# A change to a kernel

A Trainium2 kernel in raw Bass. Each change is traced through the code before it is run; then its result is given, and at the end why.

## The inputs

From the reference program:

~~~python
D_MODEL = 1024
BATCH = 1
SEQ = 512
DEPTH = 2
GRID_W = 64
CTX_LEN = 256
HEAD_DIM = 64
BLOCK = 128
EPS = 1e-6
ROPE_THETA = 10000.0
NEG_INF = -1e30
A_HEADS = 4
A_KV_HEADS = 2
WINDOW = 128
B_HEADS = 4
B_Q_RANK = 192
B_KV_RANK = 128
B_NOPE = 64
B_ROPE = 32
B_V = 64
C_HEADS = 4
C_QK = 32
C_V = 64
D_HEADS = 4
D_KV_HEADS = 2
N_EXPERTS = 16
CAPACITY_FACTOR = 2
D_EXPERT = 1024
A_COLS = A_HEADS * HEAD_DIM + 2 * A_KV_HEADS * HEAD_DIM
B_COLS = B_Q_RANK + B_KV_RANK + B_ROPE
C_COLS = 4 * C_HEADS * C_QK + C_HEADS * C_V
D_COLS = D_HEADS * HEAD_DIM + 2 * D_KV_HEADS * HEAD_DIM
IN_COLS = A_COLS + B_COLS + C_COLS + D_COLS
COL_SPLITS = (A_COLS, A_COLS + B_COLS, A_COLS + B_COLS + C_COLS)
MIX_WIDTH = A_HEADS * HEAD_DIM + B_HEADS * B_V + C_HEADS * C_V + D_HEADS * HEAD_DIM
kernel_name = "hybrid_parallel_heads_diffusion_block"
_drawn_inputs = setup_inputs
def setup_inputs(seed: int = 0) -> dict:
    key = jax.random.key(seed)
    ks = jax.random.split(key, 24)
    D, L = D_MODEL, DEPTH
    def nrm(i, shape, s):
        return jax.random.normal(ks[i], shape, jnp.float32) * s
    def gain(i, shape):
        return 1.0 + nrm(i, shape, 0.02)
    return {
        "x": nrm(0, (BATCH, SEQ, D), 1.0),
        "c": nrm(1, (BATCH, D), 1.0),
        "ctx": nrm(2, (BATCH, CTX_LEN, D), 1.0),
        "c_ctx": nrm(3, (D,), 1.0),
        "w_mod": nrm(4, (L, D, 6 * D), 0.5 * D ** -0.5),
        "b_mod": nrm(5, (L, 6 * D), 0.02),
        "g_attn": gain(6, (L, D)),
        "g_ffn": gain(7, (L, D)),
        "w_in": nrm(8, (L, D, IN_COLS), D ** -0.5),
        "a_sink": nrm(9, (L, A_HEADS), 0.5),
        "b_q_norm": gain(10, (L, B_Q_RANK)),
        "b_w_uq": nrm(11, (L, B_Q_RANK, B_HEADS * (B_NOPE + B_ROPE)), B_Q_RANK ** -0.5),
        "b_kv_norm": gain(12, (L, B_KV_RANK)),
        "b_w_ukv": nrm(13, (L, B_KV_RANK, B_HEADS * (B_NOPE + B_V)), B_KV_RANK ** -0.5),
        "c_lambda": nrm(14, (L, 4, C_QK), 0.1),
        "c_subln": gain(15, (L, C_V)),
        "d_q_norm": gain(16, (L, HEAD_DIM)),
        "d_k_norm": gain(17, (L, HEAD_DIM)),
        "w_out": nrm(18, (L, MIX_WIDTH, D), MIX_WIDTH ** -0.5),
        "w_router": nrm(19, (L, D, N_EXPERTS), D ** -0.5),
        "w_gate": nrm(20, (L, N_EXPERTS, D, D_EXPERT), D ** -0.5),
        "w_up": nrm(21, (L, N_EXPERTS, D, D_EXPERT), D ** -0.5),
        "w_down": nrm(22, (L, N_EXPERTS, D_EXPERT, D), D_EXPERT ** -0.5),
        "g_final": gain(23, (D,)),
    }
def setup_inputs(seed=0):
    import zlib
    import numpy as np
    out = dict(_drawn_inputs(seed))
    spreads = {}
    factors = {'g_attn': 8.0,
     'g_ffn': 5.832,
     'a_sink': 8.0,
     'b_q_norm': 8.0,
     'b_w_uq': 2.691,
     'b_kv_norm': 8.0,
     'c_lambda': 2.997,
     'c_subln': 8.0,
     'd_q_norm': 8.0,
     'd_k_norm': 8.0,
     'g_final': 2.905}
    for name, (base, spread) in spreads.items():
        noise = np.random.default_rng([zlib.crc32(name.encode()), seed]).standard_normal(out[name].shape)
        drawn = base * np.exp(spread * noise) if base else spread * noise
        out[name] = __import__('jax').numpy.asarray(drawn.astype(out[name].dtype))
    for name, factor in factors.items():
        out[name] = (out[name] * factor).astype(out[name].dtype)
    return out
~~~

## The kernel

This version passes the check below. Parts that the changes do not touch are left out, as marked.

~~~python
import math
from contextlib import ExitStack
import concourse.bass as bass
import numpy as np
from concourse import mybir
f32 = mybir.dt.float32
f32r = mybir.dt.float32r
u32 = mybir.dt.uint32
ALU = mybir.AluOpType
ACT = mybir.ActivationFunctionType
AX = mybir.AxisListType
P = 128
D, L = 1024, 2
KD = D // P
CTX, LAT = 256, 512
TC, TL = CTX // P, LAT // P
TT = TC + TL
NTOK = CTX + LAT
# ... lines 19 to 26 left out
NE, FE = 16, 1024
CAP_L, CAP_C = 2 * LAT // NE, 2 * CTX // NE
QUAD = 4
NQ = NE // QUAD
SECTIONS = [("B", 512, B_QR, 352), ("A", 0, 256, 512), ("C2", 1376, 0, 256), ("D", 1632, 256, 512),
# ... lines 32 to 34 left out
SLOTS = 20
# ... lines 36 to 58 left out
def key_column(t):
    return t % 2 * HALF + t // 2 * P
# ... lines 61 to 71 left out
def attention_plan(tiles):
    n = len(tiles) * SLOTS
    ready = {i * SLOTS + s + LAG: i * TURNS + v for i in range(len(tiles)) for v, s in enumerate(LAST_SLOT)}
    plan, waiting = [], None
    for s in range(n + LAG + 2):
        v = ready.get(s)
        i, at = divmod(s, SLOTS)
        jobs = []
        if at in QT_AT and i + 1 < len(tiles):
            jobs.append(("Q", i + 1, QT_AT.index(at)))
        if i and s < n:
            if at in OT_AT:
                jobs.append(("T", i - 1, OT_AT.index(at)))
            if at in OP_AT:
                jobs.append(("O", i - 1, OP_AT.index(at)))
        mult = None
# ... lines 88 to 96 stand in the diff
    name = SECTIONS[sec][0]
    return name in ("B", "D") or (name in ("A", "C1") and t >= TC)
ACT_DONE = np.cumsum([uses_act(*s) for s in STEPS])
# ... lines 100 to 114 left out
NSTAGE = 12
# ... lines 116 to 121 left out
LAM_AT = (6, 7, 8)
PAIRS = TT // 2
EARLY = {-1: (0, 1), 0: (2,), 1: (3, 4), 2: (5,)}
# ... lines 125 to 131 stand in the diff
                return n
def backbone_program(nc, A, out):
    ctx = ExitStack()
    with ctx:
        def sb(name, cols, dt=f32, rows=P):
            return ctx.enter_context(nc.sbuf_tensor(name, [rows, cols], dt))
        def sem(name):
            return ctx.enter_context(nc.semaphore(name))
        def view(tensor, p0, n, col, *dims):
            w = tensor.shape[1]
            return bass.AP(tensor, p0 * w + col, [[w, n], *[list(d) for d in dims]])
        X = sb("X", TT * D)
# ... lines 144 to 147 left out
        modcol = sb("modcol", L * 96)
        eff = sb("eff", L * 32)
        gtb = sb("gtb", 2 * D)
        rope = sb("rope", 3 * TL * 48)
        gD = sb("gD", L * 384)
        gC = sb("gC", L * 64)
        gcol = sb("gcol", L * 16)
        bgcol = sb("bgcol", L * 3)
# ... lines 156 to 166 stand in the diff
        nb = sb("nb", 2 * SLOTS)
        rs = sb("rs", 2 * SLOTS)
        rr = sb("rr", 2 * SLOTS)
# ... lines 170 to 175 left out
        ar = sb("arena", AR)
# ... lines 177 to 187 left out
        KT, VV, QN = 0, 6144, 10752
        QNW = 1152
        MS1, MS2 = QN + 640, 5 * NTOK
        QN_AT = {"A": 0, "B": 256, "C1": 640, "D": 896}
        QT, WOUT, PB, OS = 17664, 23808, 32000, 22784
        PT = (32000 + 3072, 32000 + 3840, OS + 256)
        RING, SLOT = 0, 2048
        SW = (384, 256)
        NSLOT = (11, 13)
        def places(l):
            at, p = NSLOT[l] * SLOT, {}
            for name, cols in (("XST", KD * SW[l]), ("HID", SW[l] // P * D), ("HIDT", KD * SW[l]), ("XG", SW[l] // P * D),
                               ("STL", 2 * LAT + (CTX if l == 0 else 0))):
                p[name] = at
# ... lines 202 to 220 stand in the diff
        GF = PX + 1024 + P + 96
        vecf = ar[0:L * KD // 2, GF:GF + 256]
        psS = [ctx.enter_context(nc.psum_tensor(f"psS{i}", [P, 1024], f32)) for i in range(2)]
# ... lines 224 to 227 left out
        def bank(b, p0=0, n=P, col=0, w=512):
            t, c = BANKS[b]
            return t[p0:p0 + n, c + col:c + col + w]
        def bankv(b, p0, n, col, *dims):
            t, c = BANKS[b]
            return view(t, p0, n, c + col, *dims)
        s_vec, s_vt = sem("vectors_loaded"), sem("vectors_transposed")
        s_const, s_x, s_bm = sem("consts_loaded"), sem("router_loaded"), sem("bias_loaded")
        s_xt = [sem(f"tokens_loaded{t}") for t in range(PAIRS)]
        s_bm0 = sem("bias_cleared")
        s_mused, s_scm, s_mrow, s_mT, s_mcol = (sem(n) for n in (
            "mod_slots_used", "silu_ready", "mod_row_ready", "mod_transposed", "mod_columns_ready"))
        s_silu = sem("silu_done")
        s_dve = sem("dve_chain")
        s_pin, s_pout = sem("pow_base_ready"), sem("pow_done")
        s_eff = sem("gains_ready")
        s_lamx = sem("lambda_exponents")
        s_fin0 = sem("final_squares")
        s_out = sem("out_stored")
        s_fin = sem("final_ready")
        s_xd = sem("rows_stored")
# ... lines 249 to 256 stand in the diff
        MOD_FILLS = [len(MOD_CHUNKS) // KD if i < KD else 0 for i in range(max(NSLOT))]
        NLOAD = NQ * NSTAGE * QUAD
# ... lines 259 to 265 left out
        PLANS = [attention_plan(list(range(TT))), attention_plan(list(range(TC, TT)))]
        TILES = [list(range(TT)), list(range(TC, TT))]
        NCONST = 4 + 4 * L
        rows = nc.dram_tensor("normed_rows", (NTOK, D), f32).ap()
        FP = [places(l) for l in range(L)]
# ... lines 271 to 275 left out
        def _(sp):
# ... lines 277 to 314 left out
            for l in range(L):
# ... lines 316 to 351 left out
                for j in range(NLOAD):
                    if j >= NSLOT[l]:
                        st, e = divmod(j - NSLOT[l], QUAD)
                        sp.wait_ge(z["done"], groups_done(l, 0, st, 2 if l == 0 else e // 2))
                    q, st, e = j // (NSTAGE * QUAD), j // QUAD % NSTAGE, j % QUAD
                    w, kq, slot = A[("w_gate", "w_up", "w_down")[st // 4]], st % 4, RING + j % NSLOT[l] * SLOT
                    load(ar[:, slot:slot + SLOT].rearrange("p (k n) -> p k n", k=2),
                         w[l, q * QUAD + e, kq * 256:(kq + 1) * 256, :].rearrange("(p k) n -> p k n", k=2), s_w[j % NSLOT[l]])
            sp.wait_ge(Z[L - 1]["ffn_done"], L)
            F = FP[L - 1]
            load(gfin, A["g_final"].partition_broadcast(P), s_x)
            for t in range(TL):
                sp.wait_ge(s_fin, t + 1)
# ... lines 365 to 374 stand in the diff
                nonlocal done
                base = done
                with pool.Fori(0, n) as i:
                    pool.wait_ge(s_pin, i + (base + 1))
                    nc.gpsimd.tensor_tensor(pw[:, 8:16], pw[:, 0:8], pw[:, 16:24], ALU.pow).then_inc(s_pout, 1)
                done += n
# ... lines 381 to 387 stand in the diff
                    if q == 0:
                        pool.wait_ge(z["want"], l + 1)
                    elif q == 1:
                        pool.wait_ge(z["gp"], KD)
                    else:
                        pool.wait_ge(z["ce"], (q - 1) * 2 * len(TILES[l]))
                    for i in range(nx):
                        c = 8 + q if i == 2 else 2 * q + i
                        nc.gpsimd.indirect_dma_start(
                            out=ar[:, F["XG"] + i * D:F["XG"] + (i + 1) * D], out_offset=None, in_=rows,
                            in_offset=bass.IndirectOffsetOnAxis(ap=LIU[:, c:c + 1], axis=0),
                            bounds_check=NTOK - 1).then_inc(z["xg"], 16)
            powers(1)
        @block.tensor
        def _(pe):
            def mm(o, lhsT, rhs, start=True, stop=True):
                return nc.tensor.matmul(o, lhsT, rhs, start=start, stop=stop)
            def tr(o, in_, n=P):
                return nc.tensor.transpose(o, in_, ident[0:n, 0:n])
            def features(a, x):
                return view(ar, 0, P, a + x // 2 * 256 + x % 2, (2, P))
# ... lines 409 to 443 left out
            for l in range(L):
                z = Z[l]
                def gates(sec, sent, banks, which=range(4)):
                    for n in which:
                        s, jj = n // 2, n % 2
                        j = 2 * (sec % 2) + jj
                        mm(bank(banks[n]), view(ident, 0, P, 32 * j + s, (0, P)),
                           modrow[:, l * 1536 + sec // 2 * 512:l * 1536 + sec // 2 * 512 + 512]).then_inc(z[sent], 1)
# ... lines 452 to 466 left out
                tiles, mj = TILES[l], 0
                def job(kind, i, r):
# ... lines 469 to 476 stand in the diff
                        a = qn + QN_AT[("A", "B", "D", "C1")[r]]
                        if r == 1:
                            for h in range(4):
                                last = tr(bank(b, 0, 96, h * P, P), ar[:, a + 96 * h:a + 96 * h + 96])
                        else:
                            for c in range(2):
                                tr(bank(b, col=c * P, w=P), ar[:, a + c * P:a + c * P + P])
                                last = swapped(b, (2 + c) * P, a + c * P)
                    elif kind == "T":
                        pe.wait_ge(z["Cn"], i + 1)
                        for c in range(2):
                            a = OS + c * P
                            last = tr(bank(b, col=c * P, w=P), ar[:, a:a + P])
                    else:
                        if i == 0 and r == 0:
                            pe.wait_ge(z["wo"], 80 * (l + 1))
                        pe.wait_ge(z["Og"], 4 * (i + 1))
                        for k in range(KD):
                            a = WOUT + k * D + r * 512
                            last = mm(bank(b), ar[:, qn + k * P:qn + (k + 1) * P], ar[:, a:a + 512], k == 0, k == KD - 1)
                    last.then_inc(z["mj"], 1)
                    mj += 1
# ... lines 499 to 576 left out
                        last.then_inc(z["kpe"], 1)
                pe.wait_ge(z["pact"], int(ACT_DONE[-1]))
# ... lines 579 to 585 stand in the diff
                            pe.wait_ge(z["me"], jobs_through(PLANS[l], ("Q", i, 3)) if i else len(Q_PLACE))
                        if s >= 2:
                            pe.wait_ge(z["P"], s - 1)
                        for side, ks in enumerate(parity(tiles[i], slot)):
# ... lines 590 to 598 stand in the diff
                        elif s == 1:
                            pe.wait_ge(z["gtev"], 4 * l + 1)
# ... lines 601 to 606 stand in the diff
                        pe.wait_ge(z["mixed"], v + 1)
                        if 8 <= u < 12:
                            s0 -= 1
# ... lines 610 to 615 stand in the diff
                        last.then_inc(z["T"], 1)
                    if pv is not None:
                        i, u = divmod(pv, TURNS)
                        pe.wait_ge(z["PTa"], pv + 1)
                        pe.wait_ge(z["PTd"], pv + 1)
                        kt = [k for k, _ in places_of(tiles[i], LAST_SLOT[u])]
                        if pv >= 4 and (u % 4 == 0 if 8 <= u < 12 else u % 4 == 1):
                            pe.wait_ge(z["Og"], i * 4 + u // 4)
                        if 8 <= u < 12:
# ... lines 625 to 627 left out
                            last.then_inc(z["O"], 1)
                        elif u % 2:
                            for n, k in enumerate(kt):
                                for h in range(2):
                                    a, b = PT[(pv - 1 + h) % 3] + n * P, VV + k * 768 + VCOL[u] + 64 * h
                                    last = mm(psO[64 * h:64 * h + 64, u % 4 // 2 * P:(u % 4 // 2 + 1) * P], ar[:, b:b + 64],
                                              ar[:, a:a + P], n == 0, n == len(kt) - 1)
# ... lines 635 to 679 stand in the diff
                wc = l == 0
                W = SW[l]
# ... lines 682 to 688 left out
                def turn_tokens(q, x):
                    b = x if q == 0 else 6 + x % 2
                    if q:
# ... lines 692 to 698 stand in the diff
                    if b >= 6:
                        free[b] = (z["gd"], 4 * l + x // 2 + 1) if q == 0 and x % 2 else (z["ge"], x // 2 + 1 if q == 0 else KD * q - 4 + x + 1)
                def turn_hidden(q, g):
                    pe.wait_ge(z["prod"], q * NX + g + 1)
                    for b in range(2):
                        take(6 + b)
                        for c in range(4):
                            last = tr(bank(6 + b, col=c * P, w=P), features(F["HID"] + g * D, 4 * b + c))
# ... lines 707 to 713 stand in the diff
                        take(b)
                        groups = [2] if t < TC else [0, 1]
# ... lines 716 to 724 left out
                        last.then_inc(z["cp"], 1)
# ... lines 726 to 776 left out
                pe.sem_inc(z["ffn_done"], 1)
        @block.scalar
        def _(act):
            def a_(o, i, f=ACT.Copy, **kw):
                return nc.scalar.activation(o, i, f, **kw)
# ... lines 782 to 802 left out
            for l in range(L):
# ... lines 804 to 806 left out
                def job(kind, i, r):
                    nonlocal mj
                    t = tiles[i]
                    mj += 1
                    if kind == "O":
                        return
                    if kind == "Q" and i == 0 and r == 0:
                        act.wait_ge(z["proj"], NSTEP)
                    act.wait_ge(z["mj"], mj)
                    b = (7, 6, 5, 7)[r] if kind == "Q" and i == 0 else 7
                    qt = QT + i % 2 * QTILES * P
                    if kind == "T":
                        a = QN + t * QNW + 4 * P
                        last = a_(ar[:, a:a + 256], bank(b, w=256))
                    elif r == 1:
                        last = a_(ar[0:96, qt + 4 * P:qt + 8 * P], bank(b, 0, 96, 0, 512))
                    else:
                        last = a_(ar[:, qt + Q_PLACE[r] * P:qt + (Q_PLACE[r] + 4) * P], bank(b))
                    last.then_inc(z["me"], 1)
# ... lines 826 to 929 left out
                def squares(i):
                    act.wait_ge(z["me"], jobs_through(PLANS[l], ("O", i, 1)))
# ... lines 932 to 938 stand in the diff
                        if v >= 3:
                            act.wait_ge(z["O"], v - 2)
                        w = min(len(keys_of(tiles[i], LAST_SLOT[u])), 4) * P
                        a = PT[v % 3]
                        a_(ar[:, a:a + w], psT[:, 0:w]).then_inc(z["PTa"], 1)
                    if s is not None:
                        i, slot = divmod(s, SLOTS)
                        par = i % 2 * SLOTS + slot
                        act.wait_ge(z["nb"], s + 1)
                        if s >= 4:
                            i4, s4 = divmod(s - 4, SLOTS)
                            u4 = next(u for u, x in enumerate(LAST_SLOT) if x >= s4)
                            act.wait_ge(z["T"], i4 * TURNS + u4 + 1)
                        n = half_width(tiles[i], slot)
                        a = PB + s % 4 * NTOK
                        if slot < 4:
                            a_(esk[:, i % 2 * 4 + slot:i % 2 * 4 + slot + 1], sink[:, l * 8 + slot:l * 8 + slot + 1], ACT.Exp,
                               bias=nb[:, par:par + 1])
                        a_(view(ar, 0, P, a, (n, 2), (1, n)), view(psS[s % 2], 0, P, 0, (512, 2), (1, n)), ACT.Exp, bias=nb[:, par:par + 1], scale=SCALE[slot],
# ... lines 958 to 988 stand in the diff
                def modulated(x, b):
                    a = F["XST"] + x * W
                    k = l * 32 + 16 + x
                    m = l * 96 + 48 + x
                    if wc:
                        a_(ar[:, a + 256:a + 384], bank(b, col=256, w=P), ACT.Identity, scale=eff[:, k + 8:k + 9],
                           bias=modcol[:, m + 8:m + 9])
                    a_(ar[:, a:a + 256], bank(b, w=256), ACT.Identity, scale=eff[:, k:k + 1],
                       bias=modcol[:, m:m + 1]).then_inc(z["ge"], 1)
                for x in range(0, KD, 2):
                    act.wait_ge(z["gp"], x + 1)
# ... lines 1000 to 1018 left out
                done = Z[l + 1]["sq"] if l < L - 1 else s_fin0
                for n, t in enumerate(tl):
# ... lines 1021 to 1025 left out
                    a_(ar[:, j:j + D], X[:, t * D:(t + 1) * D], ACT.Square,
                       accum_out=ss[:, c:c + 1]).then_inc(done, 1)
        @block.vector
        def _(dve):
            chain = [0]
            powers = [0]
            V = nc.vector
            def link(ins):
                chain[0] += 1
                ins.then_inc(s_dve, 1)
                dve.wait_ge(s_dve, chain[0])
            def rsqrt_begin(sums, n, count):
# ... lines 1038 to 1048 stand in the diff
            link(V.memset(pw[:, 0:16], 1.0))
            link(V.memset(pw[:, 16:24], -0.5))
            link(V.memset(scm[:, :], 0.0))
            dve.wait_ge(s_silu, 1)
            V.tensor_copy(view(scm, 0, P, 0, (1, 2), (32, KD)), view(sc, 0, P, 0, (KD, 2), (1, KD))).then_inc(s_scm, 1)
# ... lines 1054 to 1107 left out
            for l in range(L):
# ... lines 1109 to 1130 left out
                for tau in range(NSTEP + 4):
# ... lines 1132 to 1218 left out
                    if 0 <= b < TT:
# ... lines 1220 to 1235 left out
                        dve.sem_inc(z["bsd"], 1)
# ... lines 1237 to 1239 left out
                        dve.sem_inc(z["kn"], 1)
                tiles, mj = TILES[l], 0
                def job(kind, i, r):
                    nonlocal mj
                    t = tiles[i]
# ... lines 1245 to 1254 stand in the diff
                        i, u = divmod(ahead, TURNS)
                        s1 = i * SLOTS + LAST_SLOT[u]
# ... lines 1257 to 1270 left out
                            V.tensor_scalar(ar[:, b:b + n], ar[:, b:b + n], rr[:, p1:p1 + 1], None, ALU.mult).then_inc(z["mixed"], 1)
                    if s is not None:
                        i, slot = divmod(s, SLOTS)
# ... lines 1274 to 1293 left out
                            V.tensor_scalar(nb[:, par:par + 1], mx[:, par:par + 1], -SCALE[slot], None, ALU.mult).then_inc(z["nb"], 1)
# ... lines 1295 to 1302 left out
                            V.tensor_copy(ar[:, a + 512:a + w], psT[:, 512:w]).then_inc(z["PTd"], 1)
                        else:
                            dve.sem_inc(z["PTd"], 1)
                    if pv is not None and pv % 4 == 3:
# ... lines 1307 to 1317 left out
                        else:
                            o = QN + tiles[i] * QNW + 2 * g * P
                            V.tensor_copy(ar[:, o:o + 256], bank(6, w=256)).then_inc(z["Og"], 1)
                        if g == 2:
                            dve.wait_ge(z["Og"], 4 * i + 3)
# ... lines 1323 to 1325 left out
                    if pv is not None and pv % TURNS == 12:
# ... lines 1327 to 1330 left out
                        link(V.tensor_tensor(view(ar, 0, P, o, (64, 4), (1, 64)), view(ar, 0, P, o, (64, 4), (1, 64)),
                                             view(gC, 0, P, l * 64, (0, 4), (1, 64)), ALU.mult))
# ... lines 1333 to 1384 stand in the diff
                    last = (V.max_index(idx[0:48, 8 * r:8 * r + 8], v8, ar[0:48, AFF:AFF + LAT]))
                    if r < CAP_L // 8 - 1:
# ... lines 1387 to 1408 left out
                        dve.sem_inc(z["want"], 1)
                dve.sem_inc(z["lgev"], 1)
                wc = l == 0
                W = SW[l]
# ... lines 1413 to 1427 left out
                        V.tensor_tensor(X[:, a:a + 512], X[:, a:a + 512], bank(6 + n % 2), ALU.add).then_inc(z["ce"], 1)
# ... lines 1429 to 1481 left out
                dve.sem_inc(z["xready"], 1)
# ... lines 1483 to 1491 left out
    col = np.arange(P)
    before = np.where(col[None, :] >= col[:, None], 0.0, NEG)
    after = np.where(col[None, :] <= col[:, None], 0.0, NEG)
# ... lines 1495 to 1526 left out
~~~

## The check

Each version is built for the chip and then run in the instruction-level simulator with its race detector on. The run must end, and the outputs must be finite and agree with the reference within bounds. A version can fail by a data race, a semaphore race, a deadlock, NaN or inf, wrong values, a read of memory that it has not written, or a refusal by the build. The simulator fills memory that was never written with NaN and refuses most reads of bytes that still belong to an earlier tile.

## Change 1, to the kernel above

~~~diff
--- before.py
+++ after.py
@@ -88,9 +88,10 @@
         if v is not None or s >= n:
             mult, waiting = waiting, v
         plan.append((s if s < n else None, v, mult, jobs, ready.get(s + 1)))
-    last = len(tiles) - 1
-    plan.append((None, None, None, [("T", last, 0), ("O", last, 0), ("O", last, 1)], None))
     return plan
+def tail_steps(plan, early):
+    steps = [n for n, entry in enumerate(plan) if entry[0] is None][1:]
+    return {step: n for n, step in enumerate(steps[:early])}
 def uses_act(sec, t):
     return not (SECTIONS[sec][0] == "C1" and t >= TC)
 def uses_dve(sec, t):
@@ -125,7 +126,8 @@
 EVACS = {0: (0, 1, 2, 3, 4), 1: (5,)}
 def jobs_through(plan, job):
     n = len(Q_PLACE)
-    for _, _, _, jobs, _ in plan:
+    last = max(i for _, _, _, jobs, _ in plan for _, i, _ in jobs)
+    for _, _, _, jobs, _ in plan + [(None, None, None, [("T", last, 0), ("O", last, 0), ("O", last, 1)], None)]:
         for j in jobs:
             n += 1
             if j == job:
@@ -156,11 +158,13 @@
         sinkn = sb("sinkn", L * 4)
         sink = sb("sink", L * 8)
         lam = sb("lam", L * 8)
-        wrt = sb("wrt", L * KD * NE + NE)
+        wrt = sb("wrt", L * KD * NE)
         wuq = sb("wuq", 2 * 384)
         wukv = sb("wukv", 512)
         sc = sb("sc", 2 * KD)
         scm = sb("scm", KD * 32)
+        rb = sb("rb", 2 * NE)
+        rn = sb("rn", 8)
         ss = sb("ss", 16)
         pw = sb("pw", 24)
         mx = sb("mx", 2 * SLOTS)
@@ -202,19 +206,18 @@
                 at += cols
             p["YH"], p["YL"] = p["HIDT"], p["XG"]
             assert at <= TMP
-            at = NSLOT[l] * SLOT
-            n = NTOK if l == 0 else LAT
-            for name, cols in (("XN2", n * KD), ("HT2", n * KD), ("AFF", LAT), ("VAL", 64), ("DUP", 2 * P), ("LGT", NTOK),
-                               ("PRB", TT * NE), ("LG4", TT * NE)):
+            at = 34816
+            for name, cols in (("AFF", LAT), ("VAL", 64), ("DUP", 2 * P)):
                 p[name] = at
                 at += cols
             assert at <= TMP
-            p["n"], p["t0"] = n, (0 if l == 0 else TC)
             return p
         idx = sb("idx", 64, u32)
         LIU = sb("LIU", 12, u32)
         pwa, pwr = sb("pwa", 8), sb("pwr", 8)
         TMP = 36608
+        LG4, WRC = 0, TT * NE
+        XT, XROW = QT, WOUT + 7 * D
         LAMP = TMP
         tmp = ar[:, TMP:TMP + 256]
         vec, vecq = ar[0:NVEC, PX + 1024:PX + 1024 + P], ar[0:2 * L, PX + 1024 + P:PX + 1024 + P + 96]
@@ -249,8 +252,8 @@
         def sems(l, names):
             return {n: sem(f"{n}_{l}") for n in names.split()}
         Z = [sems(l, "sq xn ht htev htevd win0 win1 proj pact pdve dsq bsq bn bt btev bs bsa bsd kn kpe kt "
-                     "S nb P Cn mixed T PTa PTd O Og mj me fxn_sq fxn fht fhtev fhtevd done st silu prod y hp he gp ge cp ce xg") for l in range(L)]
-        once = {n: sem(n) for n in "open want gd gt gtev yh yl wb wo lg lgev lt pe_ex prb at dup dupT ffn_done xready".split()}
+                     "S nb P Cn mixed T PTa PTd O Og mj me xp xt done silu prod y hp he gp ge cp ce xg") for l in range(L)]
+        once = {n: sem(n) for n in "open want gd gt gtev rbp rb fg fgev yh yl wb wo lgev pe_ex prb at dup dupT ffn_done xready fxn_sq fxn xr lp st".split()}
         for z in Z:
             z.update(once)
         s_w = [sem(f"ring_slot{i}") for i in range(max(NSLOT))]
@@ -365,10 +368,9 @@
                 load(out[0, t * P:(t + 1) * P, :], ar[:, FIN + t * D:FIN + (t + 1) * D], s_out)
             sp.wait_ge(s_out, 16 * TL)
         PBANKS = (2, 3)
-        POWS = [PAIRS + 2 * TT + len(TILES[l]) + 1 for l in range(L)]
+        POWS = [PAIRS + 2 * TT + 2 * len(TILES[l]) for l in range(L)]
         @block.gpsimd
         def _(pool):
-            nc.gpsimd.memset(wrt[:, L * KD * NE:], 0.0)
             nc.gpsimd.memset(modrow[:, :], 0.0).then_inc(s_bm0, 1)
             done = 0
             def powers(n):
@@ -381,7 +383,7 @@
             for l in range(L):
                 z = Z[l]
                 powers(PAIRS + 2 * TT)
-                powers(len(TILES[l]) + 1)
+                powers(2 * len(TILES[l]))
                 nx, F = SW[l] // P, FP[l]
                 pool.wait_ge(s_xd, 16 * (l * TT + len(TILES[l])))
                 for q in range(NQ):
@@ -469,8 +471,9 @@
                     nonlocal mj
                     t = tiles[i]
                     first = kind == "Q" and i == 0
-                    b = (7, 6, 5, 7)[r] if first else 7
-                    if not first or r == 3:
+                    final = kind == "O" and i == len(tiles) - 1 and r
+                    b = (7, 6, 5, 7)[r] if first else 6 if final else 7
+                    if (not first or r == 3) and not final:
                         pe.wait_ge(z["me"], mj)
                     qn = QN + t * QNW
                     if kind == "Q":
@@ -579,7 +582,38 @@
                 pe.wait_ge(z["pdve"], int(DVE_DONE[-1]))
                 job("Q", 0, 3)
                 pe.wait_ge(z["kt"], len(K_ORDER))
-                for s, v, pv, jobs, ahead in PLANS[l]:
+                n_tiles, end = len(tiles), jobs_through(PLANS[l], ("T", len(tiles) - 1, 0))
+                def router_bias():
+                    if l == 0:
+                        pe.wait_ge(s_x, 16 * L)
+                    for k in range(2 if l == 0 else 1):
+                        for x in range(KD):
+                            m, w = l * 96 + 48 + k * 8 + x, l * P + x * NE
+                            last = mm(bank(5, col=k * NE, w=NE), view(modcol, 0, P, m, (0, P)), wrt[:, w:w + NE], x == 0, x == KD - 1)
+                    last.then_inc(z["rbp"], 1)
+                def turn_rows(n, h):
+                    c = 2 * n + h
+                    if c == 0:
+                        pe.wait_ge(z["P"], len(tiles) * SLOTS)
+                    if c >= 3:
+                        pe.wait_ge(z["xt"], c - 2)
+                    if n == n_tiles - 1:
+                        pe.wait_ge(z["me"], end + 1 + h)
+                    for x in range(4):
+                        k = 4 * h + x
+                        last = tr(bank(c % 3, col=x * P, w=P), view(X, 0, P, tiles[n] * D + k // 2 * 256 + k % 2, (2, P)))
+                    last.then_inc(z["xp"], 1)
+                def logits(n, h):
+                    t = tiles[n]
+                    pe.wait_ge(z["xt"], 2 * n + h + 1)
+                    for k in range(4 * h, 4 * h + 4):
+                        a = XT + n % 4 * D + k * P
+                        w = wrt[:, l * P + k * NE:l * P + (k + 1) * NE] if t >= TC else scm[:, WRC + k * NE:WRC + (k + 1) * NE]
+                        last = mm(bank(3, col=t * NE, w=NE), ar[:, a:a + P], w, k == 0, k == KD - 1)
+                    if h:
+                        last.then_inc(z["lp"], 1)
+                TAIL = tail_steps(PLANS[l], n_tiles - 1)
+                for step, (s, v, pv, jobs, ahead) in enumerate(PLANS[l]):
                     if s is not None:
                         i, slot = divmod(s, SLOTS)
                         if slot == 0:
@@ -590,9 +624,9 @@
                             place, r0, nr = query_place(slot, side)
                             qa = QT + (i % 2 * QTILES + place) * P
                             a = KT + KTILE[slot] * NTOK + key_column(ks[0])
-                            step = key_column(ks[1]) - key_column(ks[0]) if len(ks) > 1 else P
+                            stride = key_column(ks[1]) - key_column(ks[0]) if len(ks) > 1 else P
                             last = mm(psS[s % 2][:, 512 * side:512 * side + P * len(ks)], ar[r0:r0 + nr, qa:qa + P],
-                                      view(ar, r0, nr, a, (step, len(ks)), (1, P)))
+                                      view(ar, r0, nr, a, (stride, len(ks)), (1, P)))
                         last.then_inc(z["S"], 1)
                         if s == 0:
                             gates(2, "gt", (4, 5, 6, 4), range(3))
@@ -601,6 +635,7 @@
                             gates(2, "gt", (4, 5, 6, 4), range(3, 4))
                         elif s == 2:
                             pe.wait_ge(z["gtev"], 4 * l + 4)
+                            router_bias()
                     if v is not None:
                         i, u = divmod(v, TURNS)
                         s0 = i * SLOTS + LAST_SLOT[u]
@@ -610,6 +645,8 @@
                         if v:
                             pe.wait_ge(z["PTa"], v)
                             pe.wait_ge(z["PTd"], v)
+                        else:
+                            pe.wait_ge(z["rb"], l + 1)
                         for n, (_, at) in enumerate(places_of(tiles[i], LAST_SLOT[u])):
                             a = PB + s0 % 4 * NTOK + at
                             last = tr(psT[:, n * P:(n + 1) * P], ar[:, a:a + P])
@@ -635,45 +672,44 @@
                             last.then_inc(z["O"], 2)
                     for j in jobs:
                         job(*j)
-                pe.wait_ge(z["me"], mj)
+                    if step in TAIL:
+                        n = TAIL[step]
+                        turn_rows(n, 0)
+                        turn_rows(n, 1)
+                        if n:
+                            logits(n - 1, 0)
+                            logits(n - 1, 1)
+                F = FP[l]
+                tl = TILES[l]
+                def affinities(ts):
+                    for t in ts:
+                        o = bank(4, 0, NE, (t - TC) * P, P) if t >= TC else bank(5, 0, NE, t * P, P)
+                        last = tr(o, scm[:, LG4 + t * NE:LG4 + (t + 1) * NE])
+                    last.then_inc(z["at"], 1)
+                job("T", n_tiles - 1, 0)
+                for n in range(len(TAIL), n_tiles - 1):
+                    turn_rows(n, 0)
+                    turn_rows(n, 1)
+                    if n:
+                        logits(n - 1, 0)
+                        logits(n - 1, 1)
+                logits(n_tiles - 2, 0)
+                logits(n_tiles - 2, 1)
+                job("O", n_tiles - 1, 0)
+                pe.wait_ge(z["prb"], 2 * l + 1)
+                affinities(tl[:-1])
+                job("O", n_tiles - 1, 1)
+                turn_rows(n_tiles - 1, 0)
+                logits(n_tiles - 1, 0)
+                turn_rows(n_tiles - 1, 1)
+                logits(n_tiles - 1, 1)
+                pe.wait_ge(s_xd, 16 * (l * TT + n_tiles - 1))
+                pe.wait_ge(z["lp"], l * TT + n_tiles)
                 pe.sem_inc(z["open"], 1)
-                F = FP[l]
-                gates(5, "fht", (0, 1, 2, 3))
-                pe.wait_ge(z["fhtev"], 4)
-                tl = TILES[l]
-                for n in range(len(tl) * 2):
-                    t, g = tl[n // 2], n % 2
-                    pe.wait_ge(z["fxn"], n // 2 + 1)
-                    if 4 <= n < 8:
-                        pe.wait_ge(z["fhtev"], n - 3)
-                    elif n >= 8 and g == 0:
-                        pe.wait_ge(z["fhtev"], n // 2 + 1)
-                    elif n >= 8:
-                        pe.wait_ge(z["fhtevd"], n // 2 - 3)
-                    for c in range(4):
-                        last = tr(bank((4 + n) % 8, col=c * P, w=P), features(F["XN2"] + (t - F["t0"]) * D, 4 * g + c))
-                    last.then_inc(z["fht"], 1)
-                pe.wait_ge(z["fhtev"], 4 + len(tl))
-                pe.wait_ge(z["fhtevd"], len(tl))
-                if l == 0:
-                    pe.wait_ge(s_x, 16 * L)
-                streams = [0, 1] if l == 0 else [0]
-                for s in streams:
-                    c0, n = ((CTX, LAT), (0, CTX))[s]
-                    c0 -= F["t0"] * P
-                    for k in range(KD):
-                        last = mm(bank(s, 32 * (k % 4), 32, 0, n), wrt[:, l * P + k * NE:l * P + k * NE + 32],
-                                  ar[:, F["HT2"] + k * F["n"] + c0:F["HT2"] + k * F["n"] + c0 + n], k < 4, k >= 4)
-                last.then_inc(z["lg"], 1)
-                pe.wait_ge(z["lgev"], 2 * l + 1)
-                for t in tl:
-                    last = tr(bank(2 + t // 4, col=t % 4 * P, w=P), ar[:, F["LGT"] + t * P:F["LGT"] + (t + 1) * P])
-                last.then_inc(z["lt"], 1)
-                pe.wait_ge(z["prb"], l + 1)
-                for t in tl:
-                    o = bank(0, 0, NE, (t - TC) * P, P) if t >= TC else bank(1, 0, NE, t * P, P)
-                    last = tr(o, ar[:, F["PRB"] + t * NE:F["PRB"] + (t + 1) * NE])
-                last.then_inc(z["at"], 1)
+                pe.wait_ge(z["prb"], 2 * l + 2)
+                affinities(tl[-1:])
+                gates(5, "fg", (0, 1, 2, 3))
+                pe.wait_ge(z["fgev"], 4 * l + 4)
                 for n in range(2):
                     pe.wait_ge(z["dup"], 2 * l + n + 1)
                     tr(bank(5 + n, 0, P, 0, 48), ar[0:48, F["DUP"] + n * P:F["DUP"] + n * P + P], 48).then_inc(z["dupT"], 1)
@@ -692,7 +728,7 @@
                         take(b)
                         pe.wait_ge(z["xg"], 16 * NX * (q + 1))
                     elif x == 6:
-                        pe.wait_ge(z["lgev"], 2 * l + 2)
+                        pe.wait_ge(z["lgev"], l + 1)
                     for i in range(NX):
                         last = tr(bank(b, col=i * P, w=P), features(F["XG"] + i * D, x))
                     last.then_inc(z["gp"], 1)
@@ -707,7 +743,7 @@
                         last.then_inc(z["hp"], 1)
                         free[6 + b] = (z["he"], (q * NX + g) * 2 + b + 1)
                 def combine(q):
-                    pe.wait_ge(z["st"], q + 1)
+                    pe.wait_ge(z["st"], l * NQ + q + 1)
                     pe.wait_ge(z["yl" if wc else "y"], (q + 1) * NX)
                     for n, (t, h) in enumerate(CJ):
                         b = 6 + n % 2
@@ -932,7 +968,26 @@
                     t = tiles[i]
                     a = QN + t * QNW if i < len(tiles) - 1 else WOUT + 6 * D
                     a_(ar[:, a:a + D], X[:, t * D:(t + 1) * D], ACT.Square, accum_out=ss[:, t:t + 1]).then_inc(z["fxn_sq"], 1)
-                for s, v, pv, jobs, ahead in PLANS[l]:
+                def store_rows(i):
+                    t = tiles[i]
+                    act.wait_ge(z["fxn"], l * TT + i + 1)
+                    a = QN + t * QNW if i < len(tiles) - 1 else XROW
+                    a_(ar[:, a:a + D], X[:, t * D:(t + 1) * D], ACT.Identity, scale=rn[:, t:t + 1]).then_inc(z["xr"], 1)
+                    act.wait_ge(z["xr"], l * TT + i + 1)
+                    act.dma_start(rows[t * P:(t + 1) * P, :], ar[:, a:a + D]).then_inc(s_xd, 16)
+                def turned_rows(n, h):
+                    act.wait_ge(z["xp"], 2 * n + h + 1)
+                    if n >= 4:
+                        act.wait_ge(z["lp"], l * TT + n - 3)
+                    a = XT + n % 4 * D + h * 512
+                    a_(ar[:, a:a + 512], bank((2 * n + h) % 3)).then_inc(z["xt"], 1)
+                def exponents(n):
+                    act.wait_ge(z["pe_ex"], 4 * l + 2 * n + 1)
+                    ts = tiles[:-1] if n == 0 else tiles[-1:]
+                    e = scm[:, LG4 + ts[0] * NE:LG4 + (ts[-1] + 1) * NE]
+                    a_(e, e, ACT.Exp).then_inc(z["pe_ex"], 1)
+                TAIL = tail_steps(PLANS[l], len(tiles) - 1)
+                for step, (s, v, pv, jobs, ahead) in enumerate(PLANS[l]):
                     if v is not None:
                         i, u = divmod(v, TURNS)
                         act.wait_ge(z["T"], v + 1)
@@ -958,31 +1013,30 @@
                            accum_out=rs[:, par:par + 1]).then_inc(z["P"], 1)
                         if slot == 10 and i:
                             squares(i - 1)
+                        if slot == 16 and i:
+                            store_rows(i - 1)
                         for g in {0: (0, 1, 2), 1: (3,)}.get(s, ()):
                             act.wait_ge(z["gt"], 4 * l + g + 1)
                             a_(gtb[:, g * 512:(g + 1) * 512], bank((4, 5, 6, 4)[g])).then_inc(z["gtev"], 1)
                     for j in jobs:
                         job(*j)
+                    if step in TAIL:
+                        turned_rows(TAIL[step], 0)
+                        turned_rows(TAIL[step], 1)
                 tl = TILES[l]
                 F, W = FP[l], SW[l]
+                job("T", len(tl) - 1, 0)
+                for n in range(len(TAIL), len(tl) - 1):
+                    turned_rows(n, 0)
+                    turned_rows(n, 1)
+                exponents(0)
+                turned_rows(len(tl) - 1, 0)
                 squares(len(tl) - 1)
+                exponents(1)
+                store_rows(len(tl) - 1)
                 for n in range(4):
-                    act.wait_ge(z["fht"], n + 1)
-                    a_(gtb[:, n * 512:(n + 1) * 512], bank(n)).then_inc(z["fhtev"], 1)
-                for n, t in enumerate(tl):
-                    act.wait_ge(z["fht"], 4 + 2 * n + 1)
-                    s = 0 if t >= TC else 1
-                    x = F["XN2"] + (t - F["t0"]) * D
-                    act.dma_start(rows[t * P:(t + 1) * P, :], ar[:, x:x + D]).then_inc(s_xd, 16)
-                    for k in range(4):
-                        h = F["HT2"] + k * F["n"] + (t - F["t0"]) * P
-                        last = a_(ar[:, h:h + P], bank((4 + 2 * n) % 8, col=k * P, w=P), ACT.Identity,
-                                  scale=eff[:, l * 32 + 16 + s * 8 + k:l * 32 + 16 + s * 8 + k + 1],
-                                  bias=modcol[:, l * 96 + 48 + s * 8 + k:l * 96 + 48 + s * 8 + k + 1])
-                    last.then_inc(z["fhtev"], 1)
-                act.wait_ge(z["pe_ex"], 2 * l + 1)
-                c0 = tl[0] * NE
-                a_(ar[:, F["PRB"] + c0:F["PRB"] + TT * NE], ar[:, F["PRB"] + c0:F["PRB"] + TT * NE], ACT.Exp).then_inc(z["pe_ex"], 1)
+                    act.wait_ge(z["fg"], 4 * l + n + 1)
+                    a_(gtb[:, n * 512:(n + 1) * 512], bank(n)).then_inc(z["fgev"], 1)
                 wc = l == 0
                 NX = W // P
                 NC = 2 * len(tl)
@@ -1038,11 +1092,11 @@
                 link(V.tensor_scalar(pw[:, 0:n], sums, 1.0 / count, EPS, ALU.mult, ALU.add))
                 powers[0] += 1
                 dve.sem_inc(s_pin, 1)
-            def rsqrt_end(n):
+            def rsqrt_end(n, out=None):
                 dve.wait_ge(s_pout, powers[0])
                 link(V.tensor_tensor(pwa[:, 0:n], pw[:, 0:n], pw[:, 8:8 + n], ALU.mult))
                 link(V.scalar_tensor_tensor(pwa[:, 0:n], pwa[:, 0:n], -0.5, pw[:, 8:8 + n], ALU.mult, ALU.mult))
-                link(V.scalar_tensor_tensor(pwr[:, 0:n], pwa[:, 0:n], 1.5, pw[:, 8:8 + n], ALU.add, ALU.mult))
+                link(V.scalar_tensor_tensor(pwr[:, 0:n] if out is None else out, pwa[:, 0:n], 1.5, pw[:, 8:8 + n], ALU.add, ALU.mult))
             def rsqrt(sums, n, count):
                 rsqrt_begin(sums, n, count)
                 rsqrt_end(n)
@@ -1245,10 +1299,26 @@
                     mj += 1
                     if kind == "O":
                         dve.wait_ge(z["mj"], mj)
+                        b = 6 if i == len(tiles) - 1 and r else 7
                         g = (0 if t >= TC else 1) * D + r * 512
-                        link(V.tensor_tensor(bank(7), bank(7), gtb[:, g:g + 512], ALU.mult))
+                        link(V.tensor_tensor(bank(b), bank(b), gtb[:, g:g + 512], ALU.mult))
                         x = t * D + r * 512
-                        V.tensor_tensor(X[:, x:x + 512], X[:, x:x + 512], bank(7), ALU.add).then_inc(z["me"], 1)
+                        V.tensor_tensor(X[:, x:x + 512], X[:, x:x + 512], bank(b), ALU.add).then_inc(z["me"], 1)
+                def router_weights():
+                    dve.wait_ge(z["rbp"], l + 1)
+                    streams = range(2 if l == 0 else 1)
+                    V.tensor_copy(rb[:, 0:len(streams) * NE], bank(5, w=len(streams) * NE))
+                    for k in reversed(streams):
+                        w = view(wrt, 0, P, l * P, (NE, KD), (1, NE))
+                        o = view(scm, 0, P, WRC, (NE, KD), (1, NE)) if k else w
+                        last = V.tensor_tensor(o, w, view(eff, 0, P, l * 32 + 16 + k * 8, (1, KD), (0, NE)), ALU.mult)
+                    last.then_inc(z["rb"], 1)
+                def root_begin(i):
+                    dve.wait_ge(z["fxn_sq"], l * TT + i + 1)
+                    rsqrt_begin(ss[:, tiles[i]:tiles[i] + 1], 1, D)
+                def root_end(i):
+                    rsqrt_end(1, rn[:, tiles[i]:tiles[i] + 1])
+                    dve.sem_inc(z["fxn"], 1)
                 mj = len(Q_PLACE)
                 for s, v, pv, jobs, ahead in PLANS[l]:
                     if ahead is not None:
@@ -1333,52 +1403,58 @@
                         dve.sem_inc(z["Cn"], 1)
                     for j in jobs:
                         job(*j)
+                    if s == 2:
+                        router_weights()
+                    if s is not None and s >= SLOTS and s % SLOTS == 12:
+                        root_begin(s // SLOTS - 1)
+                    if s is not None and s >= SLOTS and s % SLOTS == 14:
+                        root_end(s // SLOTS - 1)
                 tl = TILES[l]
                 t0 = tl[0]
                 F = FP[l]
-                PRB, AFF, VAL, DUP, LGT, LG4 = (F[n] for n in ("PRB", "AFF", "VAL", "DUP", "LGT", "LG4"))
-                dve.wait_ge(z["fxn_sq"], len(tl))
-                rsqrt(ss[:, t0:TT], len(tl), D)
-                for n, t in enumerate(tl):
-                    V.tensor_scalar(ar[:, F["XN2"] + (t - t0) * D:F["XN2"] + (t - t0 + 1) * D], X[:, t * D:(t + 1) * D], pwr[:, n:n + 1], None,
-                                    ALU.mult).then_inc(z["fxn"], 1)
-                for n, t in enumerate(tl):
-                    dve.wait_ge(z["fht"], 4 + 2 * n + 2)
-                    s = 0 if t >= TC else 1
-                    for k in range(4, 8):
-                        h = F["HT2"] + k * F["n"] + (t - t0) * P
-                        last = V.tensor_scalar(ar[:, h:h + P], bank((5 + 2 * n) % 8, col=(k - 4) * P, w=P),
-                                               eff[:, l * 32 + 16 + s * 8 + k:l * 32 + 16 + s * 8 + k + 1],
-                                               modcol[:, l * 96 + 48 + s * 8 + k:l * 96 + 48 + s * 8 + k + 1], ALU.mult, ALU.add)
-                    last.then_inc(z["fhtevd"], 1)
-                dve.wait_ge(z["lg"], l + 1)
-                if l == 0:
-                    V.tensor_copy(ar[:, LGT:LGT + CTX], bank(1, w=CTX))
-                V.tensor_copy(ar[:, LGT + CTX:LGT + NTOK], bank(0)).then_inc(z["lgev"], 1)
-                dve.wait_ge(z["lt"], l + 1)
-                nt = len(tl)
-                def pv3(a):
-                    return view(ar, 0, P, a + t0 * NE, (NE, nt), (1, NE))
-                def bc3(c):
-                    return view(ar, 0, P, TMP + c, (1, nt), (0, NE))
-                V.tensor_reduce(view(ar, 0, P, LG4 + t0 * NE, (NE, TL - t0), (1, NE)), bankv(2, 0, P, t0 * P, (P, TL - t0), (1, NE), (32, 4)),
-                                AX.X, ALU.add)
-                link(V.tensor_reduce(view(ar, 0, P, LG4 + TL * NE, (NE, TT - TL), (1, NE)), bankv(3, 0, P, 0, (P, TT - TL), (1, NE), (32, 4)),
-                                     AX.X, ALU.add))
-                lt_ = view(ar, 0, P, LG4 + t0 * NE, (NE, nt), (1, NE))
-                link(V.tensor_reduce(tmp[:, 0:nt], lt_, AX.X, ALU.max))
-                link(V.tensor_tensor(pv3(PRB), lt_, bc3(0), ALU.subtract))
-                dve.sem_inc(z["pe_ex"], 1)
-                dve.wait_ge(z["pe_ex"], 2 * l + 2)
-                link(V.tensor_reduce(tmp[:, 8:8 + nt], pv3(PRB), AX.X, ALU.add))
-                link(V.reciprocal(tmp[:, 16:16 + nt], tmp[:, 8:8 + nt]))
-                V.tensor_tensor(pv3(PRB), pv3(PRB), bc3(16), ALU.mult).then_inc(z["prb"], 1)
+                AFF, VAL, DUP = (F[n] for n in ("AFF", "VAL", "DUP"))
+                def probabilities(n):
+                    ts = tl[:-1] if n == 0 else tl[-1:]
+                    nt = len(ts)
+                    dve.wait_ge(z["lp"], l * TT + len(tl) - 1 + n)
+                    for t in ts:
+                        k = 0 if t >= TC else 1
+                        last = V.scalar_tensor_tensor(scm[:, LG4 + t * NE:LG4 + (t + 1) * NE], bank(3, col=t * NE, w=NE), rn[:, t:t + 1],
+                                                      rb[:, k * NE:(k + 1) * NE], ALU.mult, ALU.add)
+                    link(last)
+                    p = view(scm, 0, P, LG4 + ts[0] * NE, (NE, nt), (1, NE))
+                    def each(c):
+                        return view(ar, 0, P, TMP + c, (1, nt), (0, NE))
+                    link(V.tensor_reduce(tmp[:, 0:nt], p, AX.X, ALU.max))
+                    link(V.tensor_tensor(p, p, each(0), ALU.subtract))
+                    dve.sem_inc(z["pe_ex"], 1)
+                    dve.wait_ge(z["pe_ex"], 4 * l + 2 * n + 2)
+                    link(V.tensor_reduce(tmp[:, 8:8 + nt], p, AX.X, ALU.add))
+                    link(V.reciprocal(tmp[:, 16:16 + nt], tmp[:, 8:8 + nt]))
+                    V.tensor_tensor(p, p, each(16), ALU.mult).then_inc(z["prb"], 1)
+                def affinities(n):
+                    ts = tl[:-1] if n == 0 else tl[-1:]
+                    dve.wait_ge(z["at"], 2 * l + n + 1)
+                    c0, c1 = max(ts[0] - TC, 0) * P, (ts[-1] - TC + 1) * P
+                    last = V.tensor_copy(ar[0:NE, AFF + c0:AFF + c1], bank(4, 0, NE, c0, c1 - c0))
+                    if l == 0 and n == 0:
+                        last = V.tensor_copy(ar[32:48, AFF:AFF + CTX], bank(5, 0, NE, 0, CTX))
+                    link(last)
+                probabilities(0)
                 link(V.memset(ar[0:48, AFF:AFF + LAT], -1.0))
                 link(V.memset(ar[0:48, DUP:DUP + 2 * P], 0.0))
-                dve.wait_ge(z["at"], l + 1)
-                link(V.tensor_copy(ar[0:NE, AFF:AFF + LAT], bank(0, 0, NE, 0, LAT)))
-                if l == 0:
-                    link(V.tensor_copy(ar[32:48, AFF:AFF + CTX], bank(1, 0, NE, 0, CTX)))
+                job("T", len(tl) - 1, 0)
+                job("O", len(tl) - 1, 0)
+                affinities(0)
+                job("O", len(tl) - 1, 1)
+                n = len(tl) - 1
+                dve.wait_ge(z["xp"], 2 * n + 2)
+                a = XT + n % 4 * D + 512
+                V.tensor_copy(ar[:, a:a + 512], bank((2 * n + 1) % 3)).then_inc(z["xt"], 1)
+                root_begin(n)
+                root_end(n)
+                probabilities(1)
+                affinities(1)
                 for r in range(CAP_L // 8):
                     v8 = ar[0:48, VAL + 8 * r:VAL + 8 * r + 8]
                     link(V.max(v8, ar[0:48, AFF:AFF + LAT]))
~~~

### Trace

1. Hunks in order.
 - `attention_plan` loses its appended T/O/O entry; `tail_steps` is new; `jobs_through` adds the entry back for counting.
 - `wrt` shrinks by NE columns; `rb` and `rn` are added.
 - `places` drops XN2, HT2, LGT, PRB and LG4, with AFF now at 34816. `LG4, WRC` sit in `scm`, and `XT, XROW` sit in the arena.
 - Semaphores: `rbp rb fg fgev xr lp xp xt` are new, and `st`, `fxn`, `fxn_sq` are now shared by both layers.
 - Pool: pow count is 2·tiles, and the `wrt` memset is gone.
 - PE: final O goes to bank 6; router bias uses bank 5; row transposes use banks 0-2; logits use bank 3; affinities use banks 4 and 5; `open` is gated on `s_xd` and `lp`.
 - ACT: `store_rows`, `turned_rows`, `exponents`.
 - DVE: `router_weights`, split roots, two-part probabilities.

2. Arena addresses. Did AFF move? Before, layer 0 gave 11·2048 + 2·6144 = 34816, and layer 1 gave 13·2048 + 2·4096 = 34816. Both equal the new constant. DUP ends at 34816+512+64+256 = 35648, below TMP. XT covers 17664 to 21760, below OS = 22784. XROW is 23808+7168 = 30976 to 32000. In `scm`, LG4 takes 0-95 and WRC 96-223 of 256 columns. All fit.

3. Router weights. `router_bias` reads the raw `wrt` after `s_x`, then increments `rbp`. DVE waits `rbp`, copies bank 5, and for layer 0 writes the scaled stream 1 into `scm` before scaling `wrt` in place (`reversed(streams)`). So both streams scale the raw weights and the bias uses unscaled ones. PE waits `rb` at v == 0, before bank 5 can take transposed probabilities. The silu columns in `scm` must be dead by then; the code that last reads them is left out.

4. Could the `rb` wait deadlock? DVE reaches `router_weights` at step 2, after its own step work. LAG is left out, so v = 0 might fall on step 2, with DVE asked for PTd first. ACT evacuates up to 512 columns, and for a narrow turn DVE copies nothing but still waits for T before `dve.sem_inc(z["PTd"], 1)`, so the width does not decide. The widths for turn 0 are in left-out lines. With v = 0 later than step 2, no cycle is visible.

5. Job counts. In the tail PE runs T, O0, O1. Final O1 skips `me` and uses bank 6; its earlier DVE reader is covered by O0's `Og >= 4*(i+1)`. Both O evacuations are on DVE, in order, so `me` reaches end+1, then end+2. `turn_rows(last, h)` waits for exactly those, and h = 0 needs only columns 0-511, which r = 0 wrote.

6. Transposes. c = 0 waits for every P, so banks 0-3 are out of use. c = 3 waits xt >= 1, and c = 11 waits xt >= 9, which means c = 8, the previous user of bank 2, is evacuated. Is X final for an early tile? `squares(i-1)` at slot 10 waits for the `me` of O(i-1,1) on ACT before the last P, so the P wait carries it. The DVE copy for c = 11 waits xp >= 12; PE reaches that only after `logits(n,0)` saw ACT's xt = 11, so the two engines' xt increments cannot swap.

7. XT reuse. n = 4 reuses slot 0; ACT waits lp >= 1, meaning the logits of n = 0 are complete. n = 5, h = 1 on DVE follows xp 12, which is behind logits(1) in PE order, and matmuls complete in program order (the Trainium skill, TensorE page). Ordered.

8. Bank 3. Each tile's logits start with k == 0, and that start clears the bits of the whole bank (the Trainium skill, PSUM page). Groups are consecutive, and the last tile's halves are separated only by transposes into another bank, so no open partial sum is lost. DVE reads bank 3 in `probabilities(0)`; PE writes it again only after `prb >= 2*l+1`. `fg` overwrites bank 3 after `prb >= 2*l+2`. Bank 4's second affinity write also follows that wait, which is after DVE's first copy.

9. Exponents. `pe_ex` goes DVE 4l+1, ACT 4l+2, DVE 4l+3, ACT 4l+4; each wait names its predecessor. DVE's memset of AFF, over old PB and PT bytes, follows lp, which is after all PV matmuls. DVE O0 waits mj, which PE sends before its `prb` wait. No cycle.

10. Powers. Slots 12 and 14 bracket one root per tile, and the last tile has its own, so there are `len(tiles)` additional requests beside the C ones, matching `2 * len(TILES[l])`. `rn[:, t]` is written by `rsqrt_end` before `fxn`, which ACT awaits.

11. Row stores. Sources for tiles before the last lie in QN, 10752 + t·1152, inside the weight ring. Each store does `.then_inc(s_xd, 16)` on one shared semaphore. Before `open`, PE does `pe.wait_ge(s_xd, 16 * (l * TT + n_tiles - 1))`: 80 for layer 0, 144 for layer 1. Can the last tile's store add to `s_xd` before that wait is met?

12. Follow the last store. ACT runs `squares`, `exponents(1)`, then `store_rows(last)`, which waits `fxn` and `xr`. `exponents(1)` needs DVE's `probabilities(1)`, which needs lp, sent by `logits(last, 1)`. That matmul stands before the `s_xd` wait in PE's stream. Nothing in ACT's chain needs anything PE issues after the wait: `open`, the second affinities and `fg` all come later and are not awaited by the store. So the sixth store may be in flight while PE waits for 80.

13. Consequence. A DMA posts its 16 as separate parts, some at once; two DMAs in flight sharing one semaphore let the earlier one's threshold pass too soon (the Trainium skill, DMA page). Here 75 from five stores plus 5 from the sixth reaches 80 while a QN row is still being read; `open` would then let weight loads overwrite it. The pool's wait for the total, 96 in layer 0, is sound, since it covers every store. Only the partial threshold is exposed. Is there an ordering through completion? ACT never waits on `s_xd`, so none closes it.

14. In likely timing the fifth store, issued at slot 16 of the last tile, has landed long before, so values would agree. A detector judging by order rather than time would still see the wait and the sixth store's increments unordered. In layer 0 this comes before any expert load, so it is also the first fault met.

15. Weighing: arithmetic, banks and counts close; left-out lines cover the mod phase and LAG. The remaining fault is the `s_xd` wait for all but the last store, which different increments can meet. The forecast is a semaphore race, with a pass possible if the detector goes by the observed arrival.

Verdict before the run: it fails with a semaphore race (chance of passing: 36 in 100).

### Result

The version failed with a semaphore race.

~~~text
SemaphoreRace: Activation (I-10910) increments semaphore 123:rows_stored from 80 to 96 and is not ordered after PE (I-4076)'s wait for it >= 80, which can be met by Activation (I-10343) (incremented it to 16), Activation (I-10471) (incremented it to 32), Activation (I-10599) (incremented it to 48), Activation (I-10727) (incremented it to 64), Activation (I-10849) (incremented it to 80) and also by Activation (I-10471) (incremented it to 32), Activation (I-10599) (incremented it to 48), Activation (I-10727) (incremented it to 64), Activation (I-10849) (incremented it to 80) and this update: on hardware the wait may pass after either.
~~~

## Trying a fix

Steps 11 to 13 found it. I-4076 is PE's layer 0 wait for 80; I-10343 to I-10849 are the five earlier ACT stores, and I-10910 is the last, raising `rows_stored` from 80 to 96. Waiting for all `n_tiles` stores leaves this layer no uncounted increment.

~~~diff
--- before.py
+++ after.py
@@ -704,5 +704,5 @@
                 turn_rows(n_tiles - 1, 1)
                 logits(n_tiles - 1, 1)
-                pe.wait_ge(s_xd, 16 * (l * TT + n_tiles - 1))
+                pe.wait_ge(s_xd, 16 * (l * TT + n_tiles))
                 pe.wait_ge(z["lp"], l * TT + n_tiles)
                 pe.sem_inc(z["open"], 1)
~~~

The wait becomes 96 in layer 0 and 160 in layer 1, the totals that the pool already awaits. The next layer's stores come after PE work behind the wait. No deadlock shows: the last store needs `exponents(1)`, whose `lp` PE sends before the wait, and the last root, whose jobs PE also issues before it. The remaining risk is a second fault in the reused columns of `scm`, the ring or left-out lines that the first stop hid. Chance of passing: 77 in 100.

The patched version passed the check.

The run confirms the repair for the checker; the patched version was not run on a chip. The patch cures the fault but adds more order than needed: `open`, the second affinities and `fg` now also wait for the last store. Its `XROW` source starts at 30976, above the rings' ends, 22528 and 26624. A separate semaphore for that store, with the pool waiting for both, would let that PE work go on before the last store has landed. That alternative is not printed as run.

## Why change 1 failed

When only DMAs add to a semaphore, an increment that a wait for at least a count does not count is safe only if it is ordered after the wait or after the increments that the wait counted; that is the checker's rule. The last store was ordered after neither.

Before the change PE had no wait on `s_xd` at this point: the rows were stored from `XN2`, at `NSLOT[l] * SLOT`, above the ring, and the pool waited for the full total.

On a chip the wait could pass with a row still being read, and weight loads released through `open` would likely overwrite it.

The trace in hindsight. The trace's verdict was right. Steps 11 to 13 decided it, and they hold. Step 13's example, 75 from five stores plus 5 from the sixth, is one possible mix; the message's own case leaves out the whole first store.

Step 12 says "second affinities and `fg` all come later and are not awaited by the store"; the code agrees, since ACT waits `fg` only after `store_rows(len(tl) - 1)`. That is also why the patched version, where PE waits for every store, does not deadlock. Step 14's doubt is settled: the checker judges by order, not by likely arrival. Steps 3 and 4 rested partly on left-out lines; the patched version leaves those parts unchanged and passes.

To carry over. When several DMAs add to one semaphore and a wait asks for fewer than all of them, check that every DMA the wait does not count is ordered after that wait or after the completions that it counts; otherwise give it its own semaphore, or wait for the full total where that cannot deadlock.
